# A change to a kernel

A Trainium2 kernel in raw Bass for eight cores. Each change is traced through the code before it is run; then its result is given, and at the end why.

## The inputs

From the reference program:

~~~python
D_MODEL = 1024
BATCH = 8
SEQ = 2048
DEPTH = 1
DEC_BATCH = 128
DEC_SEQ = 4
PAST_LEN = 16384
N_META = 16
MIX_WIDTH = D_MODEL
C_CONV = MIX_WIDTH // 2
C_POOL = MIX_WIDTH - C_CONV
CONV_WIDTH = 31
CONV_HIST = CONV_WIDTH - 1
POOL_WINDOWS = (2, 4, 8, 16)
N_POOL_GROUPS = len(POOL_WINDOWS)
POOL_GROUP = C_POOL // N_POOL_GROUPS
POOL_HIST = max(POOL_WINDOWS) - 1
D_IN = 2 * C_CONV + C_POOL
D_FF = ((8 * D_MODEL // 3 + 127) // 128) * 128
EPS = 1e-6
def setup_inputs(seed: int = 0) -> dict:
    key = jax.random.key(seed)
    ks = jax.random.split(key, 24)
    n = jax.random.normal
    f = jnp.float32
    def gain(k, shape):
        return 1.0 + 0.05 * n(k, shape, f)
    return {
        "x_prompt": n(ks[0], (BATCH, SEQ, D_MODEL), f),
        "x_sample": n(ks[1], (DEC_BATCH, DEC_SEQ, D_MODEL), f),
        "state_conv": 0.5 * n(ks[2], (DEPTH, DEC_BATCH, CONV_HIST, C_CONV), f),
        "state_pool": n(ks[3], (DEPTH, DEC_BATCH, POOL_HIST, C_POOL), f),
        "meta_tokens": n(ks[4], (N_META, D_MODEL), f),
        "norm_ffn1": gain(ks[5], (DEPTH, D_MODEL)),
        "w_ffn1_gate": n(ks[6], (DEPTH, D_MODEL, D_FF), f) * D_MODEL ** -0.5,
        "w_ffn1_up": n(ks[7], (DEPTH, D_MODEL, D_FF), f) * D_MODEL ** -0.5,
        "w_ffn1_down": n(ks[8], (DEPTH, D_FF, D_MODEL), f) * D_FF ** -0.5,
        "norm_mix": gain(ks[9], (DEPTH, D_MODEL)),
        "w_in": n(ks[10], (DEPTH, D_MODEL, D_IN), f) * D_MODEL ** -0.5,
        "b_in": 0.02 * n(ks[11], (DEPTH, D_IN), f),
        "w_dw": n(ks[12], (DEPTH, CONV_WIDTH, C_CONV), f) * CONV_WIDTH ** -0.5,
        "b_dw": 0.02 * n(ks[13], (DEPTH, C_CONV), f),
        "ln_conv_g": gain(ks[14], (DEPTH, C_CONV)),
        "ln_conv_b": 0.02 * n(ks[15], (DEPTH, C_CONV), f),
        "w_pool": n(ks[16], (DEPTH, N_POOL_GROUPS, POOL_GROUP, POOL_GROUP), f) * POOL_GROUP ** -0.5,
        "pool_scale": gain(ks[17], (DEPTH, C_POOL)),
        "w_out": n(ks[18], (DEPTH, MIX_WIDTH, D_MODEL), f) * MIX_WIDTH ** -0.5,
        "b_out": 0.02 * n(ks[19], (DEPTH, D_MODEL), f),
        "norm_ffn2": gain(ks[20], (DEPTH, D_MODEL)),
        "w_ffn2_gate": n(ks[21], (DEPTH, D_MODEL, D_FF), f) * D_MODEL ** -0.5,
        "w_ffn2_up": n(ks[22], (DEPTH, D_MODEL, D_FF), f) * D_MODEL ** -0.5,
        "w_ffn2_down": n(ks[23], (DEPTH, D_FF, D_MODEL), f) * D_FF ** -0.5,
        "norm_final": gain(jax.random.fold_in(key, 99), (D_MODEL,)),
    }
~~~

## The kernel

This version passes the check below. Parts that the changes do not touch are left out, as marked.

~~~python
import numpy as np
import concourse.bass as bass
import concourse.mybir as mybir
from contextlib import ExitStack
from concourse.bass_utils import run_bass_kernel_spmd
F32 = mybir.dt.float32
BF16 = mybir.dt.bfloat16
AF = mybir.ActivationFunctionType
ALU = mybir.AluOpType
D = 1024
KC = 8
DFF = 2816
JC = 22
CC = 512
NMETA = 16
SEQ = 2048
PT = NMETA + SEQ
NSS = 16
DSEQ = 4
ST = NSS * DSEQ
T = PT + ST
CONV_W = 31
CH = 30
PH = 15
PX = 16
WINS = (2, 4, 8, 16)
EPS = 1e-6
COL0 = (0, 1024)
NG = (1024, 1104)
NP = (1024, 1040)
TILES = (((0, 512), (512, 512)), ((0, 368), (368, 368), (736, 368)))
BLOCKS = (tuple(range(0, 8)), tuple(range(8, 17)))
NB = 17
C_BIN, C_BDW, C_LNG, C_LNB, C_PSC, C_WDW = 0, 12, 16, 20, 24, 28
NCONST = C_WDW + CONV_W * 4
NW = 12
WSLOT = 2048
DSL = 11
OSL = 4
NSTG = 5
NBO = 4
NXN = 3
NSG = 4
HMAX = 1104
CV = (1, 2)
LN_AT = (4, 3)
class Signal:
    def __init__(self, es, nc, name, events, step=1):
        self.s = es.enter_context(nc.semaphore(name))
        self.step = step
        self.value = {e: (i + 1) * step for i, e in enumerate(events)}
    def at(self, event):
        return self.value[event]
    def total(self):
        return len(self.value) * self.step
def rows_of(b):
    return min(128, T - b * 128)
def group_of(b):
    return 0 if b < 8 else 1
def local(b):
    return b * 128 - COL0[group_of(b)]
# ... lines 62 to 77 left out
def blocks_in(G, t):
    c, n = TILES[G][t]
    return [b for b in BLOCKS[G] if local(b) < c + n and local(b) + rows_of(b) > c]
def halves(G):
    b0, b1 = BLOCKS[G][-2:]
    return [(b, i) for b in BLOCKS[G][:-2] for i in range(2)] + [(b0, 0), (b1, 0), (b0, 1), (b1, 1)]
def gu_order(f, G):
    nt = len(TILES[G])
    if (f, G) != (0, 1):
        return [(j, t) for t in range(nt) for j in (0, 1)] + [(j, t) for j in range(2, JC) for t in range(nt)]
    return [(j, t) for j in range(JC) for t in range(nt)]
def gu_units(f, G, js):
    return [(f"f{f}", G, j, t) for j, t in gu_order(f, G) if j in js]
def z_units(G):
    if G == 0:
        return [("z", 0, c, t) for c in range(6) for t in range(2)]
    first = [("z", 1, c, t) for c in (0, 1) for t in (0, 1)] + [("z", 1, c, 2) for c in (0, 1)]
    return first + [("z", 1, c, t) for c in range(2, 6) for t in range(3)]
ALLJ = tuple(range(JC))
UNITS = (gu_units(0, 0, ALLJ) + gu_units(0, 1, (0,)) + z_units(0) + gu_units(0, 1, ALLJ[1:]) + z_units(1)
         + gu_units(1, 0, ALLJ) + gu_units(1, 1, ALLJ))
UNIT_NO = {u: n for n, u in enumerate(UNITS)}
def down_seq(f, G):
    return [("d", f, b, i) for b, i in halves(G)]
def ln_group(f, G):
    return {(0, 1): 0, (1, 0): 1}.get((f, G))
def cv_seq(G):
    return [("c", G, c, t) for c in range(4) for t in range(len(TILES[G]))]
def q_seq(G):
    return [("q", G, t, g) for t in range(len(TILES[G])) for g in range(4)]
DSEQ_PE = (down_seq(0, 0) + cv_seq(0) + q_seq(0) + down_seq(0, 1) + cv_seq(1) + [("o", b, h) for b in BLOCKS[0] for h in range(2)]
           + q_seq(1) + down_seq(1, 0) + [("o", b, h) for b in BLOCKS[1] for h in range(2)] + down_seq(1, 1))
DNO = {x: n for n, x in enumerate(DSEQ_PE)}
AFTER_LN = (z_units(1)[0:2], gu_units(1, 1, ALLJ)[0:2])
WEIGHTS = ([("gu", 0, 0, j) for j in ALLJ] + [("wd", 0, 0, k) for k in range(DSL)]
           + [("gu", 0, 1, 0)] + [("win", 0, c) for c in range(6)] + [("dg", 0, i) for i in range(CV[0])]
           + [("gu", 0, 1, j) for j in ALLJ[1:]] + [("wd", 0, 1, k) for k in range(DSL)]
           + [("win", 1, c) for c in range(6)] + [("dg", 1, i) for i in range(CV[1])] + [("wout", 0, k) for k in range(OSL)] + [("gu", 1, 0, j) for j in ALLJ] + [("wd", 1, 0, k) for k in range(DSL)]
           + [("wout", 1, k) for k in range(OSL)] + [("gu", 1, 1, j) for j in ALLJ] + [("wd", 1, 1, k) for k in range(DSL)])
WNO = {w: n for n, w in enumerate(WEIGHTS)}
VISITS = ([("n1", b) for b in range(NB)] + [("d1", b) for b in range(NB)] + [("out", b) for b in BLOCKS[0]]
          + [("d2", b) for b in BLOCKS[0]] + [("out", b) for b in BLOCKS[1]] + [("d2", b) for b in BLOCKS[1]])
VNO = {v: n for n, v in enumerate(VISITS)}
NORMED = [v for v in VISITS if v[0] != "d2"]
XNO = {v: n for n, v in enumerate(NORMED)}
KIND = {"n1": 0, "d1": 1, "out": 2}
POOLED = PX + HMAX
NPS = NSS * (PH + DSEQ)
def sg_users():
    users = []
    first = {}
    for u in UNITS:
        first[u] = len(users)
        if u[0] != "z":
            users.append(u)
        elif u[2] < 4:
            users += [u, u]
    return users, first
SG_USERS, SG_FIRST = sg_users()
def build_program():
    nc = bass.Bass("TRN2", target_bir_lowering=False)
    def din(name, shape):
        return nc.dram_tensor(name, list(shape), F32, kind="ExternalInput").ap()
    def dout(name, shape):
        return nc.dram_tensor(name, list(shape), F32, kind="ExternalOutput").ap()
# ... lines 143 to 150 left out
    wd = [din("wd1", (DSL, 128, WSLOT)), din("wd2", (DSL, 128, WSLOT))]
    win = din("win", (6, 128, WSLOT))
    wout = din("wout", (OSL, 128, WSLOT))
# ... lines 154 to 167 left out
    xr = nc.dram_tensor("xr", [T, D], F32).ap()
    es = ExitStack()
    def sb(name, shape, dt=F32):
        return es.enter_context(nc.sbuf_tensor("sb_" + name, list(shape), dt))
    def pst(name, shape, dt=F32):
        return es.enter_context(nc.psum_tensor(name, list(shape), dt))
    with es:
        ring = [sb(f"w{i}", (128, WSLOT), BF16) for i in range(NW)]
        hbuf = sb("h", (128, JC * HMAX), BF16)
        xT_t = [sb("xa", (128, KC * NG[0]), BF16), sb("xb", (128, KC * NG[1]), BF16)]
        stg = [sb(f"stg{i}", (128, D)) for i in range(NSTG)]
        xn_t = [sb(f"xn{i}", (128, D), BF16) for i in range(NXN)]
# ... lines 180 to 190 left out
        ident = sb("ident", (128, 128), BF16)
# ... lines 192 to 207 left out
        psd = [pst(f"psd{i}", (128, 512)) for i in range(2)]
        pst_t = [pst(f"pst{i}", (128, KC, 128), BF16) for i in range(2)]
        h = hbuf[:, :].rearrange("p (j n) -> p j n", n=HMAX)
        xT = [xT_t[G][:, :].rearrange("p (k n) -> p k n", n=NG[G]) for G in range(2)]
# ... lines 212 to 219 left out
        ssums_t = [h32[:, o + i * NPS:o + (i + 1) * NPS] for i in range(2)]
        o += 2 * NPS
        sacc = h32[:, o:o + 4 * ST].rearrange("p (c n) -> p c n", n=ST)
        assert o + 4 * ST <= JC * HMAX // 2
        psext = psx[:, :, PX:].rearrange("p g (s n) -> p g s n", n=PH + DSEQ)
        cnv = [xT[G][:, 0:KC:2, :] for G in range(2)]
        cbf_t += [sg_t[0][:, 0:256].bitcast(BF16), sg_t[0][:, 256:512].bitcast(BF16)]
        csq_t += [sg_t[2][:, 0:256].bitcast(BF16), sg_t[2][:, 256:512].bitcast(BF16)]
        ln_rstd, ln_mr = sg_t[1], sg_t[3]
        def cc(col):
            return consts[:, col:col + 1]
        def seqs(x):
            return x.rearrange("p (s i) -> p s i", i=DSEQ)
        def gu_w(n, a, kc):
            return ring[n % NW][:, (a * KC + kc) * 128:(a * KC + kc + 1) * 128]
        def flat_w(n0, flat):
            return ring[(n0 + flat // 4) % NW][:, flat % 4 * 512:(flat % 4 + 1) * 512]
        def w_src(n):
            w = WEIGHTS[n]
            if w[0] == "gu":
                return wgu[w[1]][w[3], :, :]
            if w[0] == "wd":
                return wd[w[1]][w[3], :, :]
            return {"win": win, "wout": wout, "dg": wdiag}[w[0]][w[2], :, :]
        def sig(name, events, step=1):
            return Signal(es, nc, name, events, step)
        d_const = sig("d_const", ["ident", "consts"], 16)
        d_invc = sig("d_invc", ["invc", "psext"], 16)
        d_cast = sig("d_cast", ["usext", "wpool"], 16)
        d_gb1 = sig("d_gb1", ["g1", "g2"], 16)
        d_gb2 = sig("d_gb2", ["gm", "gf"], 16)
        d_bo = [sig(f"d_bo{i}", range(i, NB, NBO), 16) for i in range(NBO)]
        d_w = [sig(f"d_w{i}", [n for n in range(len(WEIGHTS)) if n % NW == i], 16) for i in range(NW)]
        def pieces(v):
            return segments(v[1]) if v[0] in ("n1", "d1") else [("r", v[1] * 128, 0, rows_of(v[1]))]
        def out_pieces(v):
            if v[0] == "n1":
                return []
            if v[0] == "d2":
                return [x for x in segments(v[1]) if x[0] != "meta"]
            return [("r", v[1] * 128, 0, rows_of(v[1]))]
# ... lines 261 to 263 left out
        d_old = sig("d_old", range(2), 16)
        d_new = sig("d_new", ["ncp", "npp", "ncs", "nps"], 16)
        pe_g = sig("pe_g", UNITS)
        pe_u = sig("pe_u", UNITS)
        pe_d = sig("pe_d", DSEQ_PE)
        pe_wd = sig("pe_wd", [("wd", 0, 0, k) for k in range(DSL - 1)] + [("wd", 0, 1, k) for k in range(DSL - 1)]
                    + [("wout", 0, k) for k in (0, 2)] + [("wd", 1, 0, k) for k in range(DSL - 1)] + [("wout", 1, k) for k in (0, 2)]
                    + [("wd", 1, 1, k) for k in range(DSL - 1)])
        pe_t = sig("pe_t", NORMED)
        ln_steps = [(G, t, c) for G in range(2) for t in range(len(TILES[G])) for c in range(4)]
        ln_tiles = [(G, t) for G in range(2) for t in range(len(TILES[G]))]
        pe_ln = sig("pe_ln", ln_tiles)
        a_g = sig("a_g", UNITS)
# ... lines 277 to 279 left out
        a_t = sig("a_t", NORMED)
# ... lines 281 to 292 left out
        for f, G in ((0, 0), (0, 1), (2, 0), (1, 0), (2, 1), (1, 1)):
# ... lines 294 to 306 left out
        def weight_landed(n):
            return d_w[n % NW].s, d_w[n % NW].at(n)
        def weight_used(n):
# ... lines 310 to 314 left out
            if w[0] == "dg":
                return pe_d.s, pe_d.at(cv_seq(w[1])[-1])
            if w in pe_wd.value:
                return pe_wd.s, pe_wd.at(w)
            if w[0] == "wd":
                return pe_d.s, pe_d.at(("d", w[1], BLOCKS[w[2]][-1], 1))
            return pe_d.s, pe_d.at(("o", BLOCKS[w[1]][-1], w[2] // 2))
        def x_landed(v):
            x = d_x[VNO[v] % NSTG]
            return x.s, x.at((v, len(pieces(v)) - 1))
        def stored(v):
            x = d_st[VNO[v] % NSTG]
            return x.s, x.at((v, len(out_pieces(v)) - 1))
        def stage(v):
            return stg[VNO[v] % NSTG]
        def store(e, v):
            for k, (kind, r0, p0, nr) in enumerate(out_pieces(v)):
                dst = {"p": yp, "s": ys, "r": xr}[kind]
                e.dma_start(out=dst[r0:r0 + nr, :], in_=stage(v)[p0:p0 + nr, :]).then_inc(d_st[VNO[v] % NSTG].s, 16)
        def norm_kind(f):
            return "n1" if f == "f0" else "out"
        block = es.enter_context(nc.Block())
        @block.tensor
        def _(e):
            def free_pair(u):
                n = UNIT_NO[u]
                if n < 2:
                    return None, None
                was = UNITS[n - 2]
                if was[0] == "z":
                    return (a_g.s, a_g.at(was)), (a_b.s, a_b.at(was))
                return (a_g.s, a_g.at(was)), (v_un.s, v_un.at(was))
            def unit(u, w):
# ... lines 348 to 351 left out
                if j == 0:
                    k = "d1" if kind == "z" else norm_kind(kind)
                    e.wait_ge(a_t.s, a_t.at((k, blocks_in(G, t)[-1])))
                e.wait_ge(*weight_landed(n))
                for g in range(2):
# ... lines 357 to 361 left out
                for kc in range(KC):
                    ins = e.matmul(psg[pair][:, 0:N], lhsT=gu_w(n, 0, kc), rhs=xT[G][:, kc, c0:c0 + N], start=(kc == 0), stop=(kc == KC - 1))
                ins.then_inc(pe_g.s, 1)
                if free_u:
                    e.wait_ge(*free_u)
# ... lines 367 to 369 left out
            def gate_up(f, G, j, t):
                unit((f"f{f}", G, j, t), ("gu", f, G, j))
            def free_d(x):
                n = DNO[x]
                if n >= 2:
                    was = DSEQ_PE[n - 2]
                    if was[0] == "d":
                        e.wait_ge(v_x.s, v_x.at(((f"d{was[1] + 1}", was[2]), was[3])))
                    elif was[0] == "o":
                        e.wait_ge(v_x.s, v_x.at((("out", was[1]), was[2])))
                    elif was[0] == "q":
                        e.wait_ge(a_q.s, a_q.at(was))
                    else:
                        e.wait_ge(a_cv.s, a_cv.at(was))
            def down(f, b, half):
                G = group_of(b)
# ... lines 386 to 391 left out
                for j in range(JC):
# ... lines 393 to 395 left out
                    if b == BLOCKS[G][0] and flat % 4 == 0:
                        e.wait_ge(*weight_landed(n0 + flat // 4))
                    ins = e.matmul(psd[DNO[x] % 2][0:rows, :], lhsT=h[:, j, c0:c0 + rows], rhs=flat_w(n0, flat), start=(j == 0), stop=(j == JC - 1))
                    if b == BLOCKS[G][-1] and flat % 4 == 3 and flat // 4 < DSL - 1:
                        ins.then_inc(pe_wd.s, 1)
                ins.then_inc(pe_d.s, 1)
            def conv(G):
                n0 = WNO["dg", G, 0]
                for i in range(CV[G]):
                    e.wait_ge(*weight_landed(n0 + i))
                e.wait_ge(v_un.s, v_un.at(("z", G, 3, len(TILES[G]) - 1)))
                if G == 1:
                    e.wait_ge(v_hist.s, v_hist.at(3))
                for c in range(4):
                    for t, (c0, N) in enumerate(TILES[G]):
                        x = ("c", G, c, t)
                        Np = min(N, NP[G] - c0)
                        bank = psd[DNO[x] % 2]
                        free_d(x)
                        for k in range(4 * CV[G]):
                            w = ring[(n0 + k // 4) % NW][:, (k % 4 * 4 + c) * 128:(k % 4 * 4 + c + 1) * 128]
                            ins = e.matmul(bank[:, 0:Np], lhsT=w, rhs=ubuf[:, c, c0 + k:c0 + k + Np], start=(k == 0), stop=(k == 4 * CV[G] - 1))
                        ins.then_inc(pe_d.s, 1)
            def out(b):
                G = group_of(b)
                rows = rows_of(b)
                c0 = local(b)
                n0 = WNO["wout", G, 0]
                if b == BLOCKS[G][0]:
                    e.wait_ge(a_q.s, a_q.at(q_seq(G)[-1]))
                t_of = [t for t, (tc, n) in enumerate(TILES[G]) if tc < c0 + rows][-1]
                e.wait_ge(a_c.s, a_c.at((G, t_of, 3)))
                for half in range(2):
                    x = ("o", b, half)
                    free_d(x)
                    for k in range(KC):
                        flat = half * KC + k
                        if b == BLOCKS[G][0] and flat % 4 == 0:
                            e.wait_ge(*weight_landed(n0 + flat // 4))
                        lhs = cnv[G][:, k, c0:c0 + rows] if k < 4 else qbuf[:, k - 4, c0:c0 + rows]
                        ins = e.matmul(psd[DNO[x] % 2][0:rows, :], lhsT=lhs, rhs=flat_w(n0, flat), start=(k == 0), stop=(k == KC - 1))
                        if b == BLOCKS[G][-1] and k == 3:
                            ins.then_inc(pe_wd.s, 1)
                    ins.then_inc(pe_d.s, 1)
            def transpose(v):
                n = XNO[v]
                rows = rows_of(v[1])
                e.wait_ge(v_xn.s, v_xn.at(v))
                if n >= 2:
                    e.wait_ge(a_t.s, a_t.at(NORMED[n - 2]))
                for kc in range(KC):
                    ins = e.transpose(out=pst_t[n % 2][:, kc, 0:rows], in_=xn_t[n % NXN][0:rows, kc * 128:(kc + 1) * 128], identity=ident[0:rows, 0:rows])
                ins.then_inc(pe_t.s, 1)
            def q(G, t, g):
                x = ("q", G, t, g)
                c0, N = TILES[G][t]
                free_d(x)
                e.wait_ge(v_dd.s, v_dd.at((G, g)))
                e.matmul(psd[DNO[x] % 2][:, 0:N], lhsT=wpool_b[:, g, :], rhs=qbuf[:, g, c0:c0 + N], start=True, stop=True).then_inc(pe_d.s, 1)
            def ln_stats(G, t):
                N = TILES[G][t][1]
                if t == 0:
                    e.wait_ge(v_un.s, v_un.at(gu_units(G, 1 - G, ALLJ)[-1]))
                elif t >= 2:
                    e.wait_ge(v_ln.s, v_ln.at((G, t - 2, 2)))
                for c in range(4):
                    e.wait_ge(a_cs.s, a_cs.at((G, t, c)))
                    e.matmul(psg[t % 2][:, 0:N], lhsT=ones_ln[:, :], rhs=cbf_t[c][:, 0:N], start=(c == 0), stop=(c == 3), skip_group_check=True)
                    ins = e.matmul(psu[t % 2][:, 0:N], lhsT=ones_ln[:, :], rhs=csq_t[c][:, 0:N], start=(c == 0), stop=(c == 3), skip_group_check=True)
                ins.then_inc(pe_ln.s, 1)
            def down_phase(f, G):
                g = ln_group(f, G)
                done = []
                for b, half in halves(G):
# ... lines 470 to 476 left out
                    if g is not None and 0 <= t < len(TILES[g]):
                        ln_stats(g, t)
            e.wait_ge(v_const.s, v_const.total())
            for b in range(4):
                transpose(("n1", b))
# ... lines 482 to 529 left out
        def _(e):
            def sg_free(u, i):
                k = SG_FIRST[u] + i
                if k >= NSG:
                    e.wait_ge(v_un.s, v_un.at(SG_USERS[k - NSG]))
                return sg_t[k % NSG]
            def silu(f, G, j, t):
                u = (f"f{f}", G, j, t)
                N = TILES[G][t][1]
                dst = sg_free(u, 0)
                e.wait_ge(pe_g.s, pe_g.at(u))
                e.activation(out=dst[:, 0:N], in_=psg[UNIT_NO[u] % 2][:, 0:N], func=AF.Silu).then_inc(a_g.s, 1)
            def z(G, c, t):
                u = ("z", G, c, t)
                c0, N = TILES[G][t]
                pair = UNIT_NO[u] % 2
                if c < 4:
                    th, ah = sg_free(u, 0), sg_free(u, 1)
                    e.wait_ge(pe_g.s, pe_g.at(u))
                    e.activation(out=ah[:, 0:N], in_=psg[pair][:, 0:N], func=AF.Identity, bias=hb[:, c:c + 1], scale=0.5).then_inc(a_g.s, 1)
                    e.wait_ge(pe_u.s, pe_u.at(u))
                    e.activation(out=th[:, 0:N], in_=psu[pair][:, 0:N], func=AF.Tanh, bias=hb[:, 4 + c:5 + c], scale=0.5).then_inc(a_b.s, 1)
                    return
                Np = min(N, NP[G] - c0)
                for i, (bank, ready, done) in enumerate(((psg, pe_g, a_g), (psu, pe_u, a_b))):
# ... lines 555 to 557 left out
                    if N > Np:
                        ins = e.activation(out=psext[:, g, :, PH:PH + DSEQ], in_=seqs(bank[pair][:, Np:N]), func=AF.Identity, bias=cc(C_BIN + 8 + g))
                    ins.then_inc(done.s, 1)
            def deviation(v):
                n = VNO[v]
                rows = rows_of(v[1])
                if v[0] == "n1":
                    e.wait_ge(*x_landed(v))
                else:
                    e.wait_ge(v_x.s, v_x.at((v, 1)))
                    if v[0] != "d2":
                        store(e, v)
                junk = xn_t[XNO[v] % NXN] if v in XNO else xn_t[n % NXN]
                if v in XNO and XNO[v] >= NXN:
                    e.wait_ge(pe_t.s, pe_t.at(NORMED[XNO[v] - NXN]))
                e.activation(out=junk[0:rows, :], in_=stage(v)[0:rows, :], func=AF.Square, accum_out=ss[0:rows, n:n + 1]).then_inc(a_ss.s, 1)
                e.wait_ge(a_ss.s, a_ss.at(v))
                e.activation(out=sd[0:rows, n:n + 1], in_=ss[0:rows, n:n + 1], func=AF.Sqrt, scale=1.0 / D, bias=epsc[0:rows, 0:1]).then_inc(a_sd.s, 1)
            def evacuate(v):
                b = v[1]
                rows = rows_of(b)
                e.wait_ge(pe_t.s, pe_t.at(v))
                e.activation(out=xT[group_of(b)][:, :, local(b):local(b) + rows], in_=pst_t[XNO[v] % 2][:, :, 0:rows], func=AF.Copy).then_inc(a_t.s, 1)
            def q(G, t, g):
                x = ("q", G, t, g)
                c0, N = TILES[G][t]
                e.wait_ge(pe_d.s, pe_d.at(x))
                e.activation(out=qbuf[:, g, c0:c0 + N], in_=psd[DNO[x] % 2][:, 0:N], func=AF.Identity, scale=cc(C_PSC + g)).then_inc(a_q.s, 1)
            def conv(G):
                for c in range(4):
                    for t, (c0, N) in enumerate(TILES[G]):
                        x = ("c", G, c, t)
                        Np = min(N, NP[G] - c0)
                        e.wait_ge(pe_d.s, pe_d.at(x))
                        e.activation(out=c32[G][:, c, c0:c0 + Np], in_=psd[DNO[x] % 2][:, 0:Np], func=AF.Identity, bias=cc(C_BDW + c)).then_inc(a_cv.s, 1)
            def ln_copies(G, t):
                c0, N = TILES[G][t]
                if t:
                    e.wait_ge(pe_ln.s, pe_ln.at((G, t - 1)))
                else:
                    e.wait_ge(v_un.s, v_un.at(gu_units(G, 1 - G, ALLJ)[-1]))
                for c in range(4):
                    e.wait_ge(v_cv.s, v_cv.at((G, c, CONV_W - 1)))
                    e.activation(out=cbf_t[c][:, 0:N], in_=c32[G][:, c, c0:c0 + N], func=AF.Copy)
                    e.activation(out=csq_t[c][:, 0:N], in_=c32[G][:, c, c0:c0 + N], func=AF.Square).then_inc(a_cs.s, 1)
            def ln_mean(G, t):
                N = TILES[G][t][1]
                e.wait_ge(pe_ln.s, pe_ln.at((G, t)))
                if t:
                    e.wait_ge(v_ln.s, v_ln.at((G, t - 1, 3)))
                e.activation(out=ln_rstd[:, 0:N], in_=psg[t % 2][:, 0:N], func=AF.Square).then_inc(a_mean.s, 1)
            def ln_std(G, t):
                N = TILES[G][t][1]
                e.wait_ge(v_ln.s, v_ln.at((G, t, 0)))
                e.activation(out=ln_rstd[:, 0:N], in_=ln_rstd[:, 0:N], func=AF.Sqrt).then_inc(a_std.s, 1)
            def ln_out(G, t):
                c0, N = TILES[G][t]
                e.wait_ge(v_ln.s, v_ln.at((G, t, 4)))
                if t:
                    e.wait_ge(a_c.s, a_c.at((G, t - 1, 3)))
                for c in range(4):
                    e.activation(out=cnv[G][:, c, c0:c0 + N], in_=c32[G][:, c, c0:c0 + N], func=AF.Silu, bias=cc(C_LNB + c), scale=cc(C_LNG + c)).then_inc(a_c.s, 1)
            def ln_first(i):
                if i == 3:
                    ln_copies(0, 0)
                elif i == 4:
                    ln_mean(0, 0)
                    ln_copies(0, 1)
                    ln_std(0, 0)
                elif i == 5:
                    ln_mean(0, 1)
                elif i == 6:
                    ln_std(0, 1)
# ... lines 631 to 647 left out
            def store_y(b):
                e.wait_ge(v_y.s, v_y.at(("d2", b)))
                store(e, ("d2", b))
            def down_phase(f, G):
                for i, b in enumerate(BLOCKS[G]):
                    if (f, G) == (1, 0) and i:
                        store_y(b - 1)
                    deviation((f"d{f + 1}", b))
                    if f == 0 and 1 <= i < len(BLOCKS[G]) - 1:
                        evacuate(("d1", b - 1))
                    if (f, G) == (0, 1):
                        ln_first(i)
                    if (f, G) == (1, 0):
                        ln_second(i)
# ... lines 662 to 664 left out
            e.activation(out=sd[:, len(VISITS) - 1:], in_=epsc[:, 0:1], func=AF.Sqrt)
            for b in range(4):
                deviation(("n1", b))
            for b in range(4):
                evacuate(("n1", b))
            deviation(("n1", 4))
            for b in range(4, 7):
                deviation(("n1", b + 1))
                evacuate(("n1", b))
            evacuate(("n1", 7))
            e.wait_ge(d_const.s, d_const.total())
            for j, t in gu_order(0, 0):
                silu(0, 0, j, t)
                if t == 0 and 5 <= j < 14:
                    deviation(("n1", 3 + j))
                if t == 1 and 6 <= j < 15:
                    evacuate(("n1", 2 + j))
            down_phase(0, 0)
            for t in range(3):
                silu(0, 1, 0, t)
# ... lines 685 to 695 left out
            down_phase(0, 1)
            e.wait_ge(d_invc.s, d_invc.total())
            for _, _, c, t in z_units(1):
                z(1, c, t)
# ... lines 700 to 730 left out
        def _(e):
            pending = {"conv": []}
            def hidden(f, G, j, t):
                u = (f"f{f}", G, j, t)
                c0, N = TILES[G][t]
                k = SG_FIRST[u] % NSG
                e.wait_ge(a_g.s, a_g.at(u))
                e.wait_ge(pe_u.s, pe_u.at(u))
                e.tensor_tensor(out=h[:, j, c0:c0 + N], in0=psu[UNIT_NO[u] % 2][:, 0:N], in1=sg_t[k][:, 0:N], op=ALU.mult).then_inc(v_un.s, 1)
            def inverse(v):
                n = VNO[v]
                rows = rows_of(v[1])
                e.wait_ge(a_sd.s, a_sd.at(v))
                e.reciprocal(out=rs[0:rows, n:n + 1], in_=sd[0:rows, n:n + 1]).then_inc(v_rs.s, 1)
                e.wait_ge(v_rs.s, v_rs.at(v))
            def normalise(v):
                n = VNO[v]
                rows = rows_of(v[1])
                inverse(v)
                gain = {"n1": gb1, "d1": gb2, "out": gb1}[v[0]]
                e.scalar_tensor_tensor(out=xn_t[XNO[v] % NXN][0:rows, :], in0=stage(v)[0:rows, :], scalar=rs[0:rows, n:n + 1], in1=gain[0:rows, :],
                                       op0=ALU.mult, op1=ALU.mult).then_inc(v_xn.s, 1)
            def residual(v, i, x, scale):
                rows = rows_of(v[1])
                part = stage(v)[0:rows, i * 512:(i + 1) * 512]
                if i == 0:
                    e.wait_ge(*x_landed(v))
                e.wait_ge(pe_d.s, pe_d.at(x))
                e.scalar_tensor_tensor(out=part, in0=psd[DNO[x] % 2][0:rows, :], scalar=scale, in1=part, op0=ALU.mult, op1=ALU.add).then_inc(v_x.s, 1)
# ... lines 760 to 772 left out
            def conv(count):
                for _ in range(min(count, len(pending["conv"]))):
                    G, c, k = pending["conv"].pop(0)
                    Np = NP[G]
                    acc = c32[G][:, c, 0:Np]
                    if k == 4 * CV[G]:
                        e.wait_ge(a_cv.s, a_cv.at(("c", G, c, len(TILES[G]) - 1)))
                    else:
                        e.wait_ge(v_cv.s, v_cv.at((G, c, k - 1)))
                    ins = e.scalar_tensor_tensor(out=acc, in0=ubuf[:, c, k:k + Np], scalar=cc(C_WDW + k * 4 + c), in1=acc, op0=ALU.mult, op1=ALU.add)
                    ins.then_inc(v_cv.s, 1)
            def history():
                for c in range(4):
                    e.tensor_copy(out=ubuf[:, c, 0:CH], in_=ubuf[:, c, NP[0]:NP[0] + CH]).then_inc(v_hist.s, 1)
            def sample_conv(c):
                if c:
                    e.wait_ge(v_sc.s, v_sc.at((c - 1, 1)))
                u = usext[:, c, :, :]
                windows = bass.AP(tensor=u.tensor, offset=u.offset, ap=[u.ap[0], u.ap[1], [1, DSEQ], [1, CONV_W]])
                taps = consts[:, C_WDW:C_WDW + 4 * CONV_W].rearrange("p (k c) -> p c k", c=4)[:, c, :]
                e.tensor_tensor(out=sprod, in0=windows, in1=taps.unsqueeze(1).unsqueeze(1).broadcast_to([128, NSS, DSEQ, CONV_W]), op=ALU.mult).then_inc(v_sc.s, 1)
                e.wait_ge(v_sc.s, v_sc.at((c, 0)))
                e.tensor_reduce(out=seqs(sacc[:, c, :]), in_=sprod, op=ALU.add, axis=mybir.AxisListType.X).then_inc(v_sc.s, 1)
            def sample_bias(c):
                e.wait_ge(v_sc.s, v_sc.at((c, 1)))
                e.tensor_scalar(out=c32[1][:, c, NP[1]:NG[1]], in0=sacc[:, c, :], scalar1=cc(C_BDW + c), scalar2=None, op0=ALU.add)
# ... lines 799 to 838 left out
            def ln_var(G, t):
                N = TILES[G][t][1]
                e.wait_ge(a_mean.s, a_mean.at((G, t)))
                e.scalar_tensor_tensor(out=ln_rstd[:, 0:N], in0=psu[t % 2][:, 0:N], scalar=EPS, in1=ln_rstd[:, 0:N], op0=ALU.add, op1=ALU.subtract).then_inc(v_ln.s, 1)
            def ln_inverse(G, t):
                N = TILES[G][t][1]
                e.wait_ge(a_std.s, a_std.at((G, t)))
                e.reciprocal(out=ln_rstd[:, 0:N], in_=ln_rstd[:, 0:N]).then_inc(v_ln.s, 1)
                e.wait_ge(v_ln.s, v_ln.at((G, t, 1)))
                e.tensor_tensor(out=ln_mr[:, 0:N], in0=psg[t % 2][:, 0:N], in1=ln_rstd[:, 0:N], op=ALU.mult).then_inc(v_ln.s, 1)
            def ln_scale(G, t):
                c0, N = TILES[G][t]
                x = c32[G][:, :, c0:c0 + N]
                e.wait_ge(v_ln.s, v_ln.at((G, t, 2)))
                e.tensor_tensor(out=x, in0=x, in1=ln_rstd[:, 0:N].unsqueeze(1).broadcast_to([128, 4, N]), op=ALU.mult).then_inc(v_ln.s, 1)
            def ln_shift(G, t):
                c0, N = TILES[G][t]
                x = c32[G][:, :, c0:c0 + N]
                e.wait_ge(v_ln.s, v_ln.at((G, t, 3)))
                e.tensor_tensor(out=x, in0=x, in1=ln_mr[:, 0:N].unsqueeze(1).broadcast_to([128, 4, N]), op=ALU.subtract).then_inc(v_ln.s, 1)
# ... lines 859 to 875 left out
                elif n == 15:
                    ln_scale(0, 1)
                elif n == 16:
                    ln_shift(0, 1)
            def beside_second(n):
                if n < 6:
                    conv(2 if n < 5 else len(pending["conv"]))
                elif n == 8:
                    ln_var(1, 0)
                elif n == 9:
                    ln_inverse(1, 0)
                elif n == 10:
                    ln_scale(1, 0)
                elif n == 11:
                    ln_var(1, 1)
                    ln_shift(1, 0)
                elif n == 12:
                    ln_inverse(1, 1)
                elif n == 13:
                    ln_scale(1, 1)
                elif n == 14:
                    ln_var(1, 2)
                    ln_shift(1, 1)
                elif n == 15:
                    ln_inverse(1, 2)
            def down_phase(f, G):
                for n, (b, i) in enumerate(halves(G)):
                    v = (f"d{f + 1}", b)
                    residual(v, i, ("d", f, b, i), 0.5)
                    if (f, G) == (0, 1):
                        beside_first(n)
                    if (f, G) == (1, 0):
                        beside_second(n)
                    if i == 1 and f == 0:
                        normalise(v)
                    if i == 1 and f == 1:
                        finish(v)
            def out_phase(G):
                for i, b in enumerate(BLOCKS[G]):
                    v = ("out", b)
                    residual(v, 0, ("o", b, 0), 1.0)
                    if i:
                        normalise(("out", b - 1))
                    residual(v, 1, ("o", b, 1), 1.0)
                    if G == 1 and i == 0:
                        ln_scale(1, 2)
                    elif G == 1 and i == 1:
                        ln_shift(1, 2)
                normalise(v)
            def finish(v):
                n = VNO[v]
                rows = rows_of(v[1])
                inverse(v)
                x = stage(v)[0:rows, :]
                e.scalar_tensor_tensor(out=x, in0=x, scalar=rs[0:rows, n:n + 1], in1=gb2[0:rows, :], op0=ALU.mult, op1=ALU.mult).then_inc(v_y.s, 1)
# ... lines 931 to 933 left out
            e.memset(psx[:, :, 0:PX], 0.0).then_inc(v_const.s, 1)
            e.wait_ge(d_const.s, d_const.total())
            e.tensor_copy(out=ident[:, :], in_=ident32[:, :]).then_inc(v_const.s, 1)
            e.tensor_scalar(out=hb[:, :], in0=consts[:, C_BIN:C_BIN + 8], scalar1=0.5, scalar2=None, op0=ALU.mult).then_inc(v_hb.s, 1)
            e.wait_ge(d_gb1.s, d_gb1.at("g1"))
# ... lines 939 to 948 left out
            for _, _, c, t in z_units(0):
                if c < 4:
                    z(0, c, t)
            e.wait_ge(d_invc.s, d_invc.total())
            pending["conv"] = [x for x in conv_order if x[0] == 0]
            conv(3)
# ... lines 955 to 962 left out
            down_phase(0, 1)
            e.wait_ge(d_cast.s, d_cast.total())
            for _, _, c, t in z_units(1):
                if c < 4:
                    z(1, c, t)
            for c in range(4):
                sample_conv(c)
            e.wait_ge(pe_u.s, pe_u.at(z_units(1)[-1]))
            for c in range(4):
                sample_bias(c)
            pending["conv"] = [x for x in conv_order if x[0] == 1]
            conv(4)
            e.wait_ge(d_gb1.s, d_gb1.at("g2"))
            out_phase(0)
            for i, (j, t) in enumerate(gu_order(1, 0)):
                hidden(1, 0, j, t)
                if i in (2, 5, 8, 11):
                    window_sums(1, i // 3)
# ... lines 981 to 991 left out
        def _(e):
            sent = {"n": 0}
            def cast_load(count=1):
                for _ in range(count):
                    n = sent["n"]
                    if n >= len(WEIGHTS):
                        return
                    sent["n"] = n + 1
                    if n >= NW:
                        e.wait_ge(*weight_used(n - NW))
                    e.dma_start(out=ring[n % NW][:, :], in_=w_src(n), max_dma_last_dim=8192).then_inc(d_w[n % NW].s, 16)
            def add_bias(b):
                rows = rows_of(b)
                bo = d_bo[b % NBO]
                e.wait_ge(*stored(("d1", b)))
                if b >= NBO:
                    e.wait_ge(bo.s, bo.at(b - NBO))
                e.dma_start(out=xr[b * 128:b * 128 + rows, :], in_=gains["bout"][0:rows, :], accum_op=ALU.add, max_dma_last_dim=4096).then_inc(bo.s, 16)
            e.wait_ge(*x_landed(("n1", 1)))
            cast_load()
            e.wait_ge(*x_landed(("n1", 5)))
            cast_load()
            e.wait_ge(*x_landed(("n1", 7)))
            cast_load(NW - 2)
            e.dma_start(out=usext[:, :, :, :].rearrange("p c s n -> p (c s n)"), in_=sconv_t[:, :], max_dma_last_dim=8192).then_inc(d_cast.s, 16)
            e.dma_start(out=wpool_b[:, :, :].rearrange("p g n -> p (g n)"), in_=wpool[:, :]).then_inc(d_cast.s, 16)
            cast_load(JC)
            for b in BLOCKS[0][:-2]:
                add_bias(b)
            cast_load(DSL)
            for b in BLOCKS[0][-2:]:
                add_bias(b)
            cast_load(1 + 6 + CV[0] + JC - 1 + DSL)
            for b in BLOCKS[1][:-2]:
                add_bias(b)
            cast_load(6)
            for b in BLOCKS[1][-2:]:
                add_bias(b)
            cast_load(len(WEIGHTS))
        @block.sync
        def _(e):
            def load(n):
                v = VISITS[n]
                if n >= NSTG:
                    was = VISITS[n - NSTG]
                    if was[0] != "n1":
                        e.wait_ge(*stored(was))
                    if was in XNO:
                        e.wait_ge(v_xn.s, v_xn.at(was))
                if v[0] == "out":
                    bo = d_bo[v[1] % NBO]
                    e.wait_ge(bo.s, bo.at(v[1]))
                elif v[0] == "d2":
                    e.wait_ge(*stored(("out", v[1])))
                for k, (kind, r0, p0, nr) in enumerate(pieces(v)):
                    src = {"meta": meta, "p": xp, "s": xs, "r": xr}[kind]
                    e.dma_start(out=stage(v)[p0:p0 + nr, :], in_=src[r0:r0 + nr, :]).then_inc(d_x[n % NSTG].s, 16)
            def store_last(b):
                e.wait_ge(v_y.s, v_y.at(("d2", b)))
                store(e, ("d2", b))
            load(0)
            e.dma_start(out=gb1[:, :], in_=gains["g1"][:, :]).then_inc(d_gb1.s, 16)
            last = list(BLOCKS[1])
            for n in range(1, len(VISITS)):
                v = VISITS[n]
                if n >= NSTG and VISITS[n - NSTG] == ("d2", last[0]):
                    store_last(last.pop(0))
                if v == ("n1", 8):
                    e.wait_ge(pe_u.s, pe_u.at(("f0", 0, 0, 1)))
                load(n)
                if v == ("n1", 13):
                    e.dma_start(out=gb2[:, :], in_=gains["gm"][:, :]).then_inc(d_gb2.s, 16)
                    e.dma_start(out=invc[:, :], in_=invc_d[:, :]).then_inc(d_invc.s, 16)
                    e.dma_start(out=psx[:, :, PX:], in_=spool_t[:, :].rearrange("p (g n) -> p g n", n=NPS)).then_inc(d_invc.s, 16)
                    e.dma_start(out=ncs_old[:, :], in_=sconv[:, DSEQ * CC:CH * CC]).then_inc(d_old.s, 16)
                    e.dma_start(out=nps_old[:, :], in_=spool[:, DSEQ * CC:PH * CC]).then_inc(d_old.s, 16)
                if v == ("d1", 4):
                    e.wait_ge(v_xn.s, v_xn.at(("n1", NB - 1)))
                    e.dma_start(out=gb1[:, :], in_=gains["g2"][:, :]).then_inc(d_gb1.s, 16)
                if v == ("d2", 0):
                    e.wait_ge(v_xn.s, v_xn.at(("d1", NB - 1)))
                    e.dma_start(out=gb2[:, :], in_=gains["gf"][:, :]).then_inc(d_gb2.s, 16)
            e.wait_ge(v_un.s, v_un.at(("z", 1, 3, 2)))
            e.dma_start(out=ncp[:, :], in_=utail[:, :, :].rearrange("p c n -> p (c n)")).then_inc(d_new.s, 16)
            e.dma_start(out=ncs_new[:, :], in_=usnew[:, :, :].rearrange("p c n -> p (c n)")).then_inc(d_new.s, 16)
            e.wait_ge(v_dd.s, v_dd.at((1, 3)))
            e.dma_start(out=npp[:, :].rearrange("p (c n) -> p c n", n=PH), in_=ptail[:, :, PX - PH:]).then_inc(d_new.s, 16)
            e.dma_start(out=nps_new[:, :], in_=psnew[:, :, :].rearrange("p c n -> p (c n)")).then_inc(d_new.s, 16)
            for b in last:
                store_last(b)
            for x in (*d_st, d_old, d_new):
                e.wait_ge(x.s, x.total())
    return nc
_CACHE = {}
def _consts_array(inp):
    c = np.zeros((128, NCONST), np.float32)
    def put(col, vec):
        v = np.asarray(vec, np.float32).reshape(-1, 128)
        c[:, col:col + v.shape[0]] = v.T
# ... lines 1091 to 1099 left out
def _gu_layout(wa, wb, cols_a, cols_b):
    n = len(cols_a)
    out = np.empty((n, 128, 2, KC, 128), np.float32)
    wa4 = wa.reshape(KC, 128, -1, 128)
    wb4 = wb.reshape(KC, 128, -1, 128)
    for i in range(n):
        out[i, :, 0] = wa4[:, :, cols_a[i], :].transpose(1, 0, 2)
        out[i, :, 1] = wb4[:, :, cols_b[i], :].transpose(1, 0, 2)
    return out.reshape(n, 128, WSLOT)
def _half_layout(w):
    k = w.shape[0] // 128
    p = w.reshape(k, 128, 2, 512).transpose(2, 0, 1, 3).reshape(2 * k // 4, 4, 128, 512)
    return np.ascontiguousarray(p.transpose(0, 2, 1, 3), np.float32).reshape(2 * k // 4, 128, WSLOT)
def _diag_layout(w):
    out = np.zeros((max(CV), 128, 4, 4, 128), np.float32)
    for i in range(max(CV)):
        for k in range(4):
            for c in range(4):
                np.fill_diagonal(out[i, :, k, c, :], w[4 * i + k, c * 128:(c + 1) * 128])
    return out.reshape(max(CV), 128, WSLOT)
def _state_layout(s, room):
    n, p, _ = s.shape
    out = np.zeros((128, 4, n, p + room), np.float32)
    out[:, :, :, :p] = s.reshape(n, p, 4, 128).transpose(3, 2, 0, 1)
    return out.reshape(128, -1)
def _rows(a):
    return np.asarray(a).reshape(128, 4, -1).transpose(2, 1, 0).reshape(-1, CC)
# ... lines 1127 to 1180 left out
~~~

## The check

Each version is built for the chip and then run in the instruction-level simulator with its race detector on. The run must end, and the outputs must be finite and agree with the reference within bounds. A version can fail by a data race, a semaphore race, a deadlock, NaN or inf, wrong values, a read of memory that it has not written, or a refusal by the build. The simulator fills memory that was never written with NaN and refuses most reads of bytes that still belong to an earlier tile.

## Change 1, to the kernel above

~~~diff
--- before.py
+++ after.py
@@ -113,7 +113,7 @@
            + [("gu", 0, 1, 0)] + [("win", 0, c) for c in range(6)] + [("dg", 0, i) for i in range(CV[0])]
            + [("gu", 0, 1, j) for j in ALLJ[1:]] + [("wd", 0, 1, k) for k in range(DSL)]
            + [("win", 1, c) for c in range(6)] + [("dg", 1, i) for i in range(CV[1])] + [("wout", 0, k) for k in range(OSL)] + [("gu", 1, 0, j) for j in ALLJ] + [("wd", 1, 0, k) for k in range(DSL)]
-           + [("wout", 1, k) for k in range(OSL)] + [("gu", 1, 1, j) for j in ALLJ] + [("wd", 1, 1, k) for k in range(DSL)])
+           + [("gu", 1, 1, j) for j in ALLJ] + [("wd", 1, 1, k) for k in range(DSL)])
 WNO = {w: n for n, w in enumerate(WEIGHTS)}
 VISITS = ([("n1", b) for b in range(NB)] + [("d1", b) for b in range(NB)] + [("out", b) for b in BLOCKS[0]]
           + [("d2", b) for b in BLOCKS[0]] + [("out", b) for b in BLOCKS[1]] + [("d2", b) for b in BLOCKS[1]])
@@ -223,9 +223,15 @@
         assert o + 4 * ST <= JC * HMAX // 2
         psext = psx[:, :, PX:].rearrange("p g (s n) -> p g s n", n=PH + DSEQ)
         cnv = [xT[G][:, 0:KC:2, :] for G in range(2)]
+        wout_b = xT_t[0][:, :]
         cbf_t += [sg_t[0][:, 0:256].bitcast(BF16), sg_t[0][:, 256:512].bitcast(BF16)]
         csq_t += [sg_t[2][:, 0:256].bitcast(BF16), sg_t[2][:, 256:512].bitcast(BF16)]
         ln_rstd, ln_mr = sg_t[1], sg_t[3]
+        def pst_of(v):
+            n = XNO[v]
+            if n in (2, 3):
+                return psd[n - 2][:, :].bitcast(BF16).rearrange("p (k n) -> p k n", n=128)
+            return pst_t[n % 2]
         def cc(col):
             return consts[:, col:col + 1]
         def seqs(x):
@@ -245,6 +251,7 @@
             return Signal(es, nc, name, events, step)
         d_const = sig("d_const", ["ident", "consts"], 16)
         d_invc = sig("d_invc", ["invc", "psext"], 16)
+        d_wo = sig("d_wo", range(OSL), 16)
         d_cast = sig("d_cast", ["usext", "wpool"], 16)
         d_gb1 = sig("d_gb1", ["g1", "g2"], 16)
         d_gb2 = sig("d_gb2", ["gm", "gf"], 16)
@@ -267,7 +274,7 @@
         pe_u = sig("pe_u", UNITS)
         pe_d = sig("pe_d", DSEQ_PE)
         pe_wd = sig("pe_wd", [("wd", 0, 0, k) for k in range(DSL - 1)] + [("wd", 0, 1, k) for k in range(DSL - 1)]
-                    + [("wout", 0, k) for k in (0, 2)] + [("wd", 1, 0, k) for k in range(DSL - 1)] + [("wout", 1, k) for k in (0, 2)]
+                    + [("wout", 0, k) for k in (0, 2)] + [("wd", 1, 0, k) for k in range(DSL - 1)]
                     + [("wd", 1, 1, k) for k in range(DSL - 1)])
         pe_t = sig("pe_t", NORMED)
         ln_steps = [(G, t, c) for G in range(2) for t in range(len(TILES[G])) for c in range(4)]
@@ -318,7 +325,7 @@
                 return pe_wd.s, pe_wd.at(w)
             if w[0] == "wd":
                 return pe_d.s, pe_d.at(("d", w[1], BLOCKS[w[2]][-1], 1))
-            return pe_d.s, pe_d.at(("o", BLOCKS[w[1]][-1], w[2] // 2))
+            return pe_d.s, pe_d.at(("o", BLOCKS[0][-1], w[2] // 2))
         def x_landed(v):
             x = d_x[VNO[v] % NSTG]
             return x.s, x.at((v, len(pieces(v)) - 1))
@@ -420,9 +427,11 @@
                 G = group_of(b)
                 rows = rows_of(b)
                 c0 = local(b)
-                n0 = WNO["wout", G, 0]
+                n0 = WNO["wout", 0, 0]
                 if b == BLOCKS[G][0]:
                     e.wait_ge(a_q.s, a_q.at(q_seq(G)[-1]))
+                    if G == 1:
+                        e.wait_ge(d_wo.s, d_wo.total())
                 t_of = [t for t, (tc, n) in enumerate(TILES[G]) if tc < c0 + rows][-1]
                 e.wait_ge(a_c.s, a_c.at((G, t_of, 3)))
                 for half in range(2):
@@ -430,21 +439,22 @@
                     free_d(x)
                     for k in range(KC):
                         flat = half * KC + k
-                        if b == BLOCKS[G][0] and flat % 4 == 0:
+                        if b == BLOCKS[0][0] and flat % 4 == 0:
                             e.wait_ge(*weight_landed(n0 + flat // 4))
+                        w = flat_w(n0, flat) if G == 0 else wout_b[:, flat * 512:(flat + 1) * 512]
                         lhs = cnv[G][:, k, c0:c0 + rows] if k < 4 else qbuf[:, k - 4, c0:c0 + rows]
-                        ins = e.matmul(psd[DNO[x] % 2][0:rows, :], lhsT=lhs, rhs=flat_w(n0, flat), start=(k == 0), stop=(k == KC - 1))
-                        if b == BLOCKS[G][-1] and k == 3:
+                        ins = e.matmul(psd[DNO[x] % 2][0:rows, :], lhsT=lhs, rhs=w, start=(k == 0), stop=(k == KC - 1))
+                        if b == BLOCKS[0][-1] and k == 3:
                             ins.then_inc(pe_wd.s, 1)
                     ins.then_inc(pe_d.s, 1)
             def transpose(v):
                 n = XNO[v]
                 rows = rows_of(v[1])
                 e.wait_ge(v_xn.s, v_xn.at(v))
-                if n >= 2:
-                    e.wait_ge(a_t.s, a_t.at(NORMED[n - 2]))
+                if n >= 4:
+                    e.wait_ge(a_t.s, a_t.at(NORMED[n - 4 if n < 6 else n - 2]))
                 for kc in range(KC):
-                    ins = e.transpose(out=pst_t[n % 2][:, kc, 0:rows], in_=xn_t[n % NXN][0:rows, kc * 128:(kc + 1) * 128], identity=ident[0:rows, 0:rows])
+                    ins = e.transpose(out=pst_of(v)[:, kc, 0:rows], in_=xn_t[n % NXN][0:rows, kc * 128:(kc + 1) * 128], identity=ident[0:rows, 0:rows])
                 ins.then_inc(pe_t.s, 1)
             def q(G, t, g):
                 x = ("q", G, t, g)
@@ -577,7 +587,7 @@
                 b = v[1]
                 rows = rows_of(b)
                 e.wait_ge(pe_t.s, pe_t.at(v))
-                e.activation(out=xT[group_of(b)][:, :, local(b):local(b) + rows], in_=pst_t[XNO[v] % 2][:, :, 0:rows], func=AF.Copy).then_inc(a_t.s, 1)
+                e.activation(out=xT[group_of(b)][:, :, local(b):local(b) + rows], in_=pst_of(v)[:, :, 0:rows], func=AF.Copy).then_inc(a_t.s, 1)
             def q(G, t, g):
                 x = ("q", G, t, g)
                 c0, N = TILES[G][t]
@@ -668,13 +678,16 @@
             for b in range(4):
                 evacuate(("n1", b))
             deviation(("n1", 4))
-            for b in range(4, 7):
-                deviation(("n1", b + 1))
-                evacuate(("n1", b))
-            evacuate(("n1", 7))
+            for b in range(5, 8):
+                deviation(("n1", b))
+                if b < 7:
+                    evacuate(("n1", b - 1))
             e.wait_ge(d_const.s, d_const.total())
             for j, t in gu_order(0, 0):
                 silu(0, 0, j, t)
+                if (j, t) == (0, 0):
+                    evacuate(("n1", 6))
+                    evacuate(("n1", 7))
                 if t == 0 and 5 <= j < 14:
                     deviation(("n1", 3 + j))
                 if t == 1 and 6 <= j < 15:
@@ -879,7 +892,7 @@
                     ln_shift(0, 1)
             def beside_second(n):
                 if n < 6:
-                    conv(2 if n < 5 else len(pending["conv"]))
+                    conv(3 - n % 2 if n < 5 else len(pending["conv"]))
                 elif n == 8:
                     ln_var(1, 0)
                 elif n == 9:
@@ -971,7 +984,7 @@
             for c in range(4):
                 sample_bias(c)
             pending["conv"] = [x for x in conv_order if x[0] == 1]
-            conv(4)
+            conv(6)
             e.wait_ge(d_gb1.s, d_gb1.at("g2"))
             out_phase(0)
             for i, (j, t) in enumerate(gu_order(1, 0)):
@@ -1007,6 +1020,8 @@
                 if b >= NBO:
                     e.wait_ge(bo.s, bo.at(b - NBO))
                 e.dma_start(out=xr[b * 128:b * 128 + rows, :], in_=gains["bout"][0:rows, :], accum_op=ALU.add, max_dma_last_dim=4096).then_inc(bo.s, 16)
+            def cast_until(w):
+                cast_load(WNO[w] + NW + 1 - sent["n"])
             e.wait_ge(*x_landed(("n1", 1)))
             cast_load()
             e.wait_ge(*x_landed(("n1", 5)))
@@ -1015,18 +1030,23 @@
             cast_load(NW - 2)
             e.dma_start(out=usext[:, :, :, :].rearrange("p c s n -> p (c s n)"), in_=sconv_t[:, :], max_dma_last_dim=8192).then_inc(d_cast.s, 16)
             e.dma_start(out=wpool_b[:, :, :].rearrange("p g n -> p (g n)"), in_=wpool[:, :]).then_inc(d_cast.s, 16)
-            cast_load(JC)
-            for b in BLOCKS[0][:-2]:
-                add_bias(b)
-            cast_load(DSL)
-            for b in BLOCKS[0][-2:]:
-                add_bias(b)
-            cast_load(1 + 6 + CV[0] + JC - 1 + DSL)
-            for b in BLOCKS[1][:-2]:
-                add_bias(b)
-            cast_load(6)
-            for b in BLOCKS[1][-2:]:
-                add_bias(b)
+            for j in range(1, JC):
+                cast_until(("gu", 0, 1, j))
+                if j % 2 and j < 17:
+                    add_bias(BLOCKS[0][j // 2])
+            cast_until(("win", 1, 5))
+            e.wait_ge(pe_d.s, pe_d.at(("o", BLOCKS[0][-2], 1)))
+            for j in range(JC):
+                cast_until(("gu", 1, 0, j))
+                if j % 2 and j < 19:
+                    add_bias(BLOCKS[1][j // 2])
+            e.wait_ge(pe_u.s, pe_u.at(gu_units(1, 0, ALLJ)[-1]))
+            for k in range(OSL):
+                e.dma_start(out=wout_b[:, k * WSLOT:(k + 1) * WSLOT], in_=wout[k, :, :], max_dma_last_dim=8192).then_inc(d_wo.s, 16)
+            cast_until(("wd", 1, 0, 2))
+            for b in BLOCKS[1][1::2]:
+                e.wait_ge(pe_d.s, pe_d.at(("o", b, 1)))
+                cast_load()
             cast_load(len(WEIGHTS))
         @block.sync
         def _(e):
@@ -1050,9 +1070,10 @@
                 e.wait_ge(v_y.s, v_y.at(("d2", b)))
                 store(e, ("d2", b))
             load(0)
+            load(1)
             e.dma_start(out=gb1[:, :], in_=gains["g1"][:, :]).then_inc(d_gb1.s, 16)
             last = list(BLOCKS[1])
-            for n in range(1, len(VISITS)):
+            for n in range(2, len(VISITS)):
                 v = VISITS[n]
                 if n >= NSTG and VISITS[n - NSTG] == ("d2", last[0]):
                     store_last(last.pop(0))
@@ -1068,7 +1089,7 @@
                 if v == ("d1", 4):
                     e.wait_ge(v_xn.s, v_xn.at(("n1", NB - 1)))
                     e.dma_start(out=gb1[:, :], in_=gains["g2"][:, :]).then_inc(d_gb1.s, 16)
-                if v == ("d2", 0):
+                if v == ("d2", 5):
                     e.wait_ge(v_xn.s, v_xn.at(("d1", NB - 1)))
                     e.dma_start(out=gb2[:, :], in_=gains["gf"][:, :]).then_inc(d_gb2.s, 16)
             e.wait_ge(v_un.s, v_un.at(("z", 1, 3, 2)))
~~~

### Trace

1. Hunks, in the diff's order.
 - `WEIGHTS`, `pe_wd`: lose `("wout", 1, k)`.
 - `wout_b`: new view of `xT_t[0]`, with new semaphore `d_wo`.
 - `pst_of`: n1 blocks 2 and 3 transpose into `psd[0]` and `psd[1]` as bf16.
 - `weight_used`, `out(b)`: wout weights tied to group 0; group 1 reads `wout_b`.
 - `transpose`, `evacuate`: new bank and waits `n - 4 if n < 6 else n - 2`.
 - Scalar prologue: evacuations of n1 blocks 6 and 7 move behind the first silu.
 - `beside_second`, `conv(6)`: vector pacing.
 - Pool queue: new `cast_until` schedule, four `d_wo` loads.
 - Sync queue: `load(1)` before `g1`; the `gf` load of `gb2` moves from `("d2", 0)` to `("d2", 5)`.

2. Weight indices. `gu` 0,0 takes 0..21, `wd` 0,0 22..32, `gu` 0,1,0 33, `win` 0 34..39, `dg` 0 40, `gu` 0,1 41..61, `wd` 0,1 62..72, `win` 1 73..78, `dg` 1 79..80, `wout` 81..84, `gu` 1,0 85..106, `wd` 1,0 107..117, `gu` 1,1 from 118. Removing four entries shifts ring slots consistently, because every slot is `n % NW` of `WNO`. The out(0) releases are k = 0 and 2 on `pe_wd` at `k == 3` of each half, and k = 1 and 3 on `pe_d`. The increments on `b == BLOCKS[0][-1]` number two, matching the two events kept. This agrees.

3. Is `wout_b` legal and free when written? `xT_t[0]` has 8 * 1024 = 8192 bf16 columns; four loads of 2048 fill exactly 0..8191. Reads are `flat * 512` with flat at most 15, ending at 8192. The Pool queue waits `pe_u` of the last unit of `gu_units(1, 0, ALLJ)`; matmuls complete in program order by the Trainium skill's TensorE page, so those units and out(0), which precedes them in `DSEQ_PE`, have finished reading. The load casts F32 to bf16 on the Pool queue, where casting is allowed. The reader waits `d_wo.total()` = 64 at block 8, all four loads complete. Closed on the printed lines; the definition of `c32` is left out.

4. Do n1 blocks 2 and 3 fit in `psd`? A (128, 512) F32 bank is 2 KiB, which as bf16 is 1024 columns = 8 x 128. The first `psd` users are downs 0 and 1, for which `free_d` waits nothing. The units before them wait `a_t` of `("n1", 7)` at t = 1 of j = 0, and scalar evacuates 2 and 3 before 7. The reads have ended.

5. Do the transpose waits cover bank reuse? n = 4 reuses `pst_t[0]` after block 0 and waits a_t of 0; n = 5 waits 1; n = 6 waits 4; n = 7 waits 5; n = 8 waits 6. Correct users each time.

6. Could the moved evacuations lock TensorE and ScalarE? silu(0,0) needs unit (0, t 0), which waits a_t of block 3 only, evacuated earlier. Transposes 6 and 7 need evacuations 4 and 5, both before silu. `deviation(("n1", 7))` waits `pe_t` of block 4. Unit (0, t 1) needs block 7, and the order for (0,0) begins (0,0),(1,0),(0,1), so evacuation 7 after the first silu is in time. Where TensorE issues transposes 4 to 7 is left out; no cycle shows in the printed waits.

7. Does the Pool schedule starve a consumer? `cast_until(w)` sends through index `WNO[w] + 12`, the last needing `w` used. `("win", 1, 5)` at 78 sends through 90, so `wout` 81..84 is available before the wait on out block 6. Biases for blocks 0 to 7 go at j = 1, 3, .., 15, before that wait, so the group 0 `out` loads can proceed. Biases for 8 to 16 go at j = 1..17 of the next loop. `("wd", 1, 0, 2)` at 109 sends through 121, covering all of `wd` 1,0 up to 117 before the waits on blocks 9, 11, 13 and 15. No cycle here.

8. Vector pacing: `3 - n % 2` gives 3, 2, 3, 2, 3 and n = 5 drains the rest. Each step still waits its predecessor on `v_cv` or `a_cv`, so only the rate changes.

9. Sync prologue: `load(1)` has no wait (1 < NSTG) and slot 1 is fresh; `gb1` follows. Closed.

10. The `gf` move. In the loop `load(n)` runs first, then:
 `if v == ("d2", 5):` wait `v_xn`, then load `gb2` from `gains["gf"]`.
 Visit numbers: n1 0..16, d1 17..33, out of group 0 34..41, d2 of group 0 42..49. So `("d2", 5)` is 47, and 47 - NSTG = 42 is `("d2", 0)`. Does `load(47)` wait for something that needs `gf`? `was = ("d2", 0)` is not n1, so sync runs `e.wait_ge(*stored(was))`.

11. Who meets that wait? `stored(("d2", 0))` is raised by `store(e, ("d2", 0))`, issued on the scalar queue by `store_y(0)` after `e.wait_ge(v_y.s, v_y.at(("d2", b)))`. `v_y` is raised only by `finish(("d2", 0))`, which multiplies by `gb2[0:rows, :]`, and that must hold `gf`. Before the move, `gf` was issued after `load(42)`, whose slot wait is on visit 37, `("out", 3)`: no dependence on any d2 result. Now it sits behind `load(47)` on the same queue.

12. Is `finish` gated on `gf`? The wait on `d_gb2.at("gf")` is not in the printed lines. The passing version needs an ordering between that DMA and the vector read, and `d_gb2` is the only semaphore the DMA raises; a missing gate would be an unordered read there. With the gate, vector waits for `gf`, sync waits for the store of block 0, and scalar waits for `v_y`: a closed cycle on every schedule. Without a gate, block 0 at least would be scaled by `gm`, and later reads of `gb2` would be unordered with the `gf` load, a data race instead. Can another engine send `gf`? Only that one line does.

13. Weighing. Steps 2 to 9 leave no failure before down_phase(1, 0). The cycle of steps 10 to 12 is certain once vector reaches the final gain for group 0: sync cannot issue `gf` until block 0 is stored, and block 0 cannot be finished without `gf`. The forecast is a deadlock; a data race is the fallback only if no gate on `gf` exists in the unprinted lines.

Verdict before the run: it deadlocks (chance of passing: 3 in 100).

### Result

The version deadlocked.

~~~text
DeadlockException: Deadlock detected!
simulate(): machine quiescent with 5 timeline(s) still parked — deadlock:
  Core 0: DVE waits for SP, SP waits for ACT, ACT waits for DVE.
  Core 0: DVE is stuck at I-11115 (EventSemaphore, just before kernel.py:772): d_gb2 (Sem105) is 16 and must be >= 32. SP I-12106 (DMACopy, kernel.py:1094) would add 16, but comes 4 instructions after I-12102, where SP is stuck.
  Core 0: SP is stuck at I-12102 (EventSemaphore, just before kernel.py:1068): d_st2 (Sem129) is 80 and must be >= 96. ACT I-9357 (DMACopy, kernel.py:340) would add 16, but comes 5 instructions after I-9352, where ACT is stuck; 6 more instructions would add to it.
  Core 0: ACT is stuck at I-9352 (EventSemaphore, just before kernel.py:583): v_x (Sem156) is 50 and must be >= 52. DVE I-11118 (TensorScalarPtr, kernel.py:772) would add 1, but comes 3 instructions after I-11115, where DVE is stuck; 51 more instructions would add to it.
  Core 0: PE is stuck at I-5620 (EventSemaphore, just before kernel.py:405): v_x (Sem156) is 50 and must be >= 51. DVE I-11118 (TensorScalarPtr, kernel.py:772) would add 1, but comes 3 instructions after I-11115, where DVE is stuck; 51 more instructions would add to it.
  Core 0: PL is stuck at I-11892 (EventSemaphore, just before kernel.py:1015): pe_wd (Sem137) is 22 and must be >= 23. PE I-6051 (Matmult, kernel.py:405) would add 1, but comes 431 instructions after I-5620, where PE is stuck; 19 more instructions would add to it.
~~~

## Trying a fix

Steps 10 to 12 found it: DVE's `d_gb2` at 16, needing 32, is the unsent `gf`; SP's `d_st2` at 80, needing 96, is `stored(("d2", 0))` in `load(47)`. The repair sends `gf` after visit 46, the last load that needs no d2 result.

~~~diff
--- before.py
+++ after.py
@@ -1090,5 +1090,5 @@
                     e.wait_ge(v_xn.s, v_xn.at(("n1", NB - 1)))
                     e.dma_start(out=gb1[:, :], in_=gains["g2"][:, :]).then_inc(d_gb1.s, 16)
-                if v == ("d2", 5):
+                if v == ("d2", 4):
                     e.wait_ge(v_xn.s, v_xn.at(("d1", NB - 1)))
                     e.dma_start(out=gb2[:, :], in_=gains["gf"][:, :]).then_inc(d_gb2.s, 16)
~~~

`load(46)` waits for `("out", 7)`, visit 41, and for the store of `("out", 4)`; neither needs `gf`. The `v_xn` wait still protects `gm`, and with `gf` sent DVE can enter `down_phase(1, 0)`. The main risk is a second fault that the deadlock hid: group 1 reads `wout_b` and Pool's waits on its out blocks have not run. The printed waits show no cycle and the 8192 columns fit. Chance of passing: 90 in 100.

The patched version passed the check.

The run confirms that the cycle is gone and that nothing it hid fails the check: group 1's reads of `wout_b` and Pool's waits on its out blocks now run. The patched version was not run on a chip. The patch cures the fault; it gives up only one visit of the move, since `gf` no longer follows `load(47)`. Placing it at `("d2", 0)` to `("d2", 3)` would break the cycle too.

## Why change 1 failed

The rule, from the code and the message: a queue stuck at a wait issues nothing behind it. Before the change `gf` followed `load(42)`, ahead of every load that reuses a d2 slot, so no wait in front of it needed a d2 result. The hang-debugging page of the Trainium skill lists unsatisfiable waits as a cause of hangs, so a chip would hang too (not run).

The trace in hindsight. The forecast of a deadlock was right; steps 10 and 11 decided it, by comparing `load(47)` with the sole `gf` load.

Step 12: "scalar waits for `v_y`" is false: ACT is parked at `v_x` >= 52, in `deviation(("d2", 0))`. Step 13: "once vector reaches the final gain for group 0" is false: DVE stops before the first `d2` residual, with `v_x` at 50 (34 from d1, 16 from out).

Step 3: "out(0), which precedes them in `DSEQ_PE`" is false: `DSEQ_PE` lists no units. The data give the order: the unit j = 0, t = 1, ahead of the last one that Pool waits for, needs `a_t` of `("out", 7)`, which follows that block's residuals.

Step 12's gate rested on left-out lines; the message settles that it exists, so the data-race fallback falls away.

To carry over. When a load is moved later on a queue, list the waits it now follows, those that recycle staging slots included, and check whether any needs a result that waits, on any engine, for that same load.
